# A change to a kernel

A Trainium2 kernel in raw Bass. Each change is traced through the code before it is run; then its result is given, and at the end why.

## The inputs

From the reference program:

~~~python
D_MODEL = 1024
BATCH = 1
SEQ = 1024
DEPTH = 1
D_MIX = D_MODEL
SSM_WIDTH = D_MIX // 2
SSM_GROUP = 16
SSM_GROUPS = SSM_WIDTH // SSM_GROUP
SSM_STATE = 64
MLA_HEADS = 4
QK_NOPE = 128
QK_ROPE = 64
QK_DIM = QK_NOPE + QK_ROPE
V_HEAD = 128
MLA_WIDTH = MLA_HEADS * V_HEAD
Q_LORA = 256
KV_LORA = 128
PLE_DIM = 256
ROPE_THETA = 10000.0
Q_BLOCK = 128
LN_EPS = 1e-5
RMS_EPS = 1e-6
DT_MIN = 1e-3
DT_MAX = 1e-1
MAX_POS_OFFSET = 4096
DEEPNORM_ALPHA = (2 * DEPTH) ** 0.25
DEEPNORM_BETA = (8 * DEPTH) ** -0.25
IN_SPLITS = (SSM_WIDTH, SSM_WIDTH, Q_LORA, KV_LORA, QK_ROPE, MLA_WIDTH)
D_IN = sum(IN_SPLITS)
IN_SPLIT_POINTS = tuple(int(v) for v in np.cumsum(IN_SPLITS)[:-1])
GRID_W = 64
HEAD_DIM = 64
N_HEADS_DIL = 8
N_HEADS_NA = 8
WIDTH_DIL = N_HEADS_DIL * HEAD_DIM
WIDTH_NA = N_HEADS_NA * HEAD_DIM
DIL_PATTERNS = ((128, 1), (512, 4), (2048, 16))
QUERY_BLOCK = 64
NA_ROWS_MAX = 8
NA_COLS = 16
T5_BUCKETS = 32
T5_MAX_DISTANCE = 1024
D_FF = 2816
CONV_WIDTH = 3
def setup_inputs(seed=0):
    out = dict(first_inputs(seed))
    for name, value in second_inputs(seed + 1).items():
        if name != "x":
            out[name + "_2"] = value
    return out
def setup_inputs(seed=0):
    import zlib
    import numpy as np
    out = dict(_drawn_inputs(seed))
    spreads = {}
    factors = {'a_re': 64.0,
     'a_im': 64.0,
     'log_dt': 64.0,
     'b_re': 64.0,
     'b_im': 64.0,
     'c_re': 64.0,
     'c_im': 64.0,
     'b_glu': 8.0,
     'q_norm_g': 8.0,
     'kv_norm_g': 8.0,
     'g_mix_2': 8.0,
     'g_ffn_2': 3.758,
     'conv_b_2': 8.0,
     'g_final_2': 2.704}
    for name, (base, spread) in spreads.items():
        noise = np.random.default_rng([zlib.crc32(name.encode()), seed]).standard_normal(out[name].shape)
        drawn = base * np.exp(spread * noise) if base else spread * noise
        out[name] = __import__('jax').numpy.asarray(drawn.astype(out[name].dtype))
    for name, factor in factors.items():
        out[name] = (out[name] * factor).astype(out[name].dtype)
    return out
~~~

## The kernel

This version passes the check below. Parts that the changes do not touch are left out, as marked.

~~~python
import math
from contextlib import ExitStack
import numpy as np
import concourse.bass as bass
from concourse import mybir
F32 = mybir.dt.float32
I32 = mybir.dt.int32
F32R = mybir.dt.float32r
ALU = mybir.AluOpType
ACT = mybir.ActivationFunctionType
P = 128
SEQ = 1024
D = 1024
FT = D // P
BANK = 512
PAGE = 1024
RING = 4
PAGES, FRONT = 50, 12
# ... lines 19 to 22 left out
PAIRS = GROUPS // 2
STEP = P // GC
# ... lines 25 to 28 left out
N_UP = 22
# ... lines 30 to 43 left out
def program(nc, t, out):
    with ExitStack() as ctx:
        sems = {}
        def S(name):
            if name not in sems:
                sems[name] = ctx.enter_context(nc.semaphore(name))
            return sems[name]
        front = ctx.enter_context(nc.sbuf_tensor("front", [P, FRONT * PAGE], F32))
        back = ctx.enter_context(nc.sbuf_tensor("back", [P, (PAGES - FRONT) * PAGE], F32))
        pages_at = nc.sbuf_base - PAGES * PAGE * 4
        def cols(a, b, parts=P):
            if b <= FRONT * PAGE:
                return front[0:parts, a:b]
            return back[0:parts, a - FRONT * PAGE:b - FRONT * PAGE]
        def rounded_pages(name, a, n):
            return [nc.alloc_sbuf_tensor_at(f"{name}_{k}", [P, PAGE], F32R, offset=pages_at + at * PAGE * 4)[:, :]
                    for k, at in enumerate(range(a, a + n) if isinstance(a, int) else a)]
        ps = ctx.enter_context(nc.psum_tensor("ps", [P, 8, BANK], F32))
        def sb(name, cols, dt=F32):
            return ctx.enter_context(nc.sbuf_tensor(f"sb_{name}", [P, cols], dt))
        def page(a, n=1, off=0):
            return cols(a * PAGE + off, (a + n) * PAGE + off)
        def pages(a, n):
            return page(a, n).rearrange("p (k t) -> p k t", k=n)
        def two(b):
            return ps[:, b:b + 2, :].rearrange("p a b -> p (a b)")
# ... lines 70 to 75 left out
        ada = sb("ada", 48)
# ... lines 77 to 139 left out
        VTR = pages(16, 4)
        MRG, GT = pages(20, FT), pages(38, 2)
        U2_G, P1_G, U3_G, S2_G = (cols(40 * PAGE + BANK * k, 40 * PAGE + BANK * (k + 1)) for k in range(4))
        ACTV, UPB, UPC = pages(20, 6), pages(38, 2), pages(18, 2)
        ACT_BACK = [42, 43, 44, 45, 46, 47, 48, 49, 28, 29, 30, 31, 26, 27, 18, 19]
# ... lines 145 to 151 stand in the diff
                 .rearrange("p (k t) -> p k t", k=FT) for n, a in (("h_high", 4), ("h_low", 42))]
        HH, HL = ([x[:, k, :] for k in range(FT)] for x in H_ALL)
        WR = rounded_pages("w_parts", 34, 4)
        WR_LAST = rounded_pages("w_parts_last", 42, 2)
        WR_1 = rounded_pages("w_parts_1", 36, 4)
        MH, ML = rounded_pages("mix_high", (15, 46, 48, 49, 42, 43, 44, 45), 8), \
            rounded_pages("mix_low", (16, 17, 18, 19, 24, 25, 26, 27), 8)
        UH, UL = rounded_pages("u_high", (12, 13, 14, 20, 21, 22, 23, 40), 8), \
            rounded_pages("u_low", (16, 17, 18, 19, 24, 25, 26, 27), 8)
        GATE_FIRST = rounded_pages("gate_first", 20, 2)
        AR = rounded_pages("ffn_parts", (32, 33, 40, 41, 12, 13, 14, 15), 8)
        WR_UP = rounded_pages("up_parts", (16, 17, 34, 36, 35, 37), 6)
        def rounded(name, a, n):
# ... lines 165 to 170 stand in the diff
        TG_HIGH = [of_half(rounded(f"tg_high{i}", a, 2)) for i, a in enumerate((26, 22, 12))] + \
# ... lines 172 to 177 stand in the diff
        T_LOW = [of_half(rounded(f"t_low{i}", a, 2)) for i, a in enumerate((30, 40, 14))] + \
            [quarter(rounded("t_low3", 42, 4).rearrange("p (k t) -> p k t", k=4), 0, 1)]
        BH = rounded_pages("branch_high", (12, 13, 14, 15, 32, 33, 40, 41), 8)
        BL = rounded_pages("branch_low", (28, 29, 30, 31, 16, 17, 18, 19), 8)
        WR_GATES = rounded_pages("gate_parts", (34, 36, 35, 37, 32, 33), 6)
        gate_spill = nc.dram_tensor("gates", (16, P, SEQ), F32, kind="Internal").ap()
        act_spill = nc.dram_tensor("activations", (16, P, SEQ), F32, kind="Internal").ap()
        x_spill = nc.dram_tensor("residual", (D, SEQ), F32, kind="Internal").ap()\
# ... lines 186 to 259 left out
        def attention_dve(dve, A, bufs, items, per_turn, turns, scale, before):
            SBUF, PTB = bufs
            n, step, used = len(items), 0, 0
            for what in steps_of(items, per_turn, turns):
# ... lines 264 to 266 left out
                if isinstance(what, str):
                    _, dst, times = turns[int(what)]
# ... lines 269 to 356 left out
        def dl_pe(pe):
            for u in range(DL_UNITS + DL_OUT):
                if u < DL_UNITS:
                    hp, b = divmod(u, 8)
                    first = dl_window(b)[0]
# ... lines 362 to 607 left out
        def spread_tiles(pe, x, bank=4):
# ... lines 609 to 612 left out
        def norm_pe(pe, N, kts, src, ones_, centered, T, ready=None, parts=FT):
# ... lines 614 to 626 left out
        ADDED = {"rms_ffn": 7, "final": 4}
# ... lines 628 to 630 left out
            return tiles_to("rms_ffn", 0) + SUMMED.index(N) + k - ADDED[N] + 1
        def square_act(act, N, k, src, T):
            if k - 2 >= ADDED[N]:
                act.wait_ge(S("norm_square_used"), summed_to(N, k - 2))
            elif k >= 2:
                act.wait_ge(S("tile_added"), added_to(N, k - 2))
            act.activation(T[k % 2], src(k), ACT.Square).then_inc(S("norm_square"), 1)
        def square_dve(dve, N, k, T):
            if k == 0:
                return
            dve.wait_ge(S("norm_square"), squares_to(N, k + 1))
            if k >= 2:
                dve.wait_ge(S("tile_added"), added_to(N, k - 1))
            dve.tensor_tensor(T[2], T[0] if k == 1 else T[2], T[k % 2], ALU.add).then_inc(S("tile_added"), 1)
# ... lines 645 to 660 left out
            return tiles_to("rms_ffn", 0) + 2 + h
# ... lines 662 to 730 left out
        def rstd_dve(dve, N, kts, src, centered, T, between=None):
# ... lines 732 to 804 left out
        B_V2 = B_QK1 + 16
        B_QK2 = B_V2 + 4
        B_MERGE = B_QK2 + 16
        B_WOUT2 = B_MERGE + 24
# ... lines 809 to 833 stand in the diff
        up_dve = [("t", 1), ("t", 2), ("t", 4), ("t", 3), ("left_v", 0), ("right_v", 0), ("left_g", 0), ("right_g", 0),
                  ("s1", 2), ("left_v", 1), ("right_v", 1), ("s4", 2), ("left_g", 1), ("right_g", 1), ("c11", 2),
                  ("s1", 3), ("c22", 2)]
        up_act = [("v", 0), ("g", 0), ("gelu", 0), ("v", 1), ("p1", 2), ("g", 1), ("u2", 2), ("gelu", 1), ("u3", 2)]
        for n_ in range(FIRST + 1, N_GATES + 1):
            gates_dve += [("s4", n_)] * (n_ < N_GATES) + [("c12", n_ - 1)]
            gates_act += [("c21", n_ - 1), ("g", n_ - 1)] + [("p1", n_)] * (n_ < N_GATES) + [("v", n_ - 1)]
            if n_ < N_GATES:
                gates_dve += [("c11", n_)] + [("s1", n_ + 1)] * (n_ + 1 < N_GATES) + [("c22", n_)]
                gates_act += [("u2", n_), ("u3", n_)]
        for n_ in range(FIRST + 1, N_UP + 1):
            up_dve += [("s4", n_)] * (n_ < N_UP) + [("left_g", n_ - 1), ("right_g", n_ - 1), ("c12", n_ - 1)] + \
                [("left_v", n_ - 1), ("right_v", n_ - 1)]
            up_act += [("c21", n_ - 1), ("g", n_ - 1)] + [("p1", n_)] * (n_ < N_UP) + [("gelu", n_ - 1), ("v", n_ - 1)]
# ... lines 848 to 871 stand in the diff
            at = kk % N_UP
            return ACTV[:, (16 + at) % 6, :] if at < 6 else page(ACT_BACK[at - 6])
        @block.sync
        def _(sp):
            def load(b, q, src, cols=PAGE):
                sp.dma_start(ring[:, b % RING, 0:cols], src).then_inc(S(f"w_landed{b % RING}"), 16)
            def loads(base, first, srcs):
                for j, (src, cols) in enumerate(srcs):
                    if not (isinstance(first, int) and first + j < RING):
                        sp.wait_ge(S("w_used"), first + (j - RING + 1))
                    load(base + j, None, src, cols)
            def tile_of(w, m):
                return (w[bass.ds(m, 1)].rearrange("a p n -> (a p) n"), w.shape[2])
# ... lines 885 to 895 left out
            loads(B_GLU, B_GLU, [tile_of(t["w_glu"], m) for m in range(2)])
            loads(B_PP, B_PP, [tile_of(t["w_pp"], m) for m in range(2)])
            def slot_free(b):
                o = b - RING
# ... lines 900 to 906 stand in the diff
            def stage(b0, per, its, srcs):
                for j, (src, cols) in enumerate(srcs(0)):
                    name, count = slot_free(b0 + j)
                    sp.wait_ge(S(name), count)
                    load(b0 + j, None, src, cols)
                if its > 1:
                    kinds = KINDS[b0 - B_WOUT:b0 - B_WOUT + per]
                    more = {"w_split": kinds.count("split"), "raw_used": kinds.count("raw")}
                    with sp.Fori(1, its) as i:
                        for j, (src, cols) in enumerate(srcs(i)):
                            name, count = slot_free(b0 + per + j)
                            sp.wait_ge(S(name), i * more[name] + (count - more[name]))
                            load(b0 + j, None, src, cols)
# ... lines 920 to 944 left out
            for hp in range(4):
                if hp >= 2:
                    sp.wait_ge(S("na_scores_read"), 16 * (hp - 1))
                for i in range(2):
                    for r in range(16):
                        first = min(max(r - 4, 0), 8)
# ... lines 951 to 976 left out
            sp.wait_ge(S("tile_done"), GATES.done(N_GATES - 1, 5))
# ... lines 978 to 982 left out
            first_gates(1)
            for m in range(4, 8):
                branch_block(m)
# ... lines 986 to 992 stand in the diff
                if 4 <= n < 20:
                    sp.wait_ge(S("ffn_ready"), n - 3)
                    sp.wait_ge(S("spilled"), 32 + 16 * (n - 4))
# ... lines 996 to 1011 left out
        def _(pool):
# ... lines 1013 to 1059 left out
            for k in range(4):
# ... lines 1061 to 1063 left out
                pool.tensor_tensor(ML[k], GS[:, k, :], MH[k].bitcast(F32), ALU.subtract).then_inc(S("gs_split"), 1)
            pool.wait_ge(S("mla_out"), 32)
            pool.dma_start(PT_IN, t["pT"].rearrange("(k p) t -> p k t", p=P)).then_inc(S("p_landed"), 16)
            def split(b, i=0, per=0):
                n, more = nth(b), KINDS[b - B_WOUT:b - B_WOUT + per].count("split")
                pool.wait_ge(S(f"w_landed{b % RING}"), i * (16 * per // RING) + 16 * (b // RING + 1))
# ... lines 1070 to 1075 stand in the diff
                    pool.wait_ge(S("tile_done"), UP.all_done() - 4 + 2 * (b - B_DOWN))
                elif b == B_DOWN + N_UP - 1:
                    pool.wait_ge(S("ffn_split"), N_UP + 8)
                elif b >= B_DOWN + 2:
                    pool.wait_ge(S("down_used"), 2 * (b - B_DOWN) - 2)
                raw = ring[:, b % RING, :]
                parts = WR_1 if b < B_V1 else WR if b < B_DOWN + N_UP - 1 else [None, WR_LAST[0], None, WR_LAST[1]]
# ... lines 1083 to 1085 left out
                pool.tensor_tensor(parts[2 + n % 2], raw, parts[n % 2].bitcast(F32),
                                   ALU.subtract).then_inc(S("w_split"), 1)
            def split_stage(b0, per, its):
                kinds = KINDS[b0 - B_WOUT:b0 - B_WOUT + per]
                for j in range(per):
                    if kinds[j] == "split":
                        split(b0 + j)
                if its > 1:
                    with pool.Fori(1, its) as i:
                        for j in range(per):
                            if kinds[j] == "split":
                                split(b0 + j, i, per)
# ... lines 1098 to 1135 left out
            def split_sums(X, free):
                split0 = parts_before(X)
                for s, (n, p) in enumerate(X.order):
                    parts, src = block_parts(X, s), block_weights(X, n, p)
                    pool.wait_ge(S("w_high"), split0 + s + 1)
                    pool.tensor_tensor(parts[:, BANK:], src, parts[:, 0:BANK].bitcast(F32), ALU.subtract)\
                        .then_inc(S("w_split"), 1)
                    if p == 1:
                        a11, a21, a22, s2 = (block_weights(X, n, x) for x in (1, 5, 4, 6))
                        second = X.base + 2 * n + 1
# ... lines 1146 to 1160 stand in the diff
            for b in range(B_DOWN, B_DOWN + N_UP):
                split(b)
        @block.scalar
        def _(act):
# ... lines 1165 to 1185 left out
            def z(tile, dst, func):
                act.wait_ge(S("z_tile"), tile + 1)
                src = two(2 * (tile % 2))
                if tile < 4:
                    dst = dst.rearrange("p (s n) -> p n s", s=STEP)
# ... lines 1191 to 1282 left out
            def high(k, ready, count, src):
                act.wait_ge(S(ready), count)
                act.activation(HH[k], src[:, k, :], ACT.Copy).then_inc(S("h_high"), 1)
# ... lines 1286 to 1336 left out
            for j in range(2):
                act.wait_ge(S("dil_v_tiles"), j + 1)
                act.activation(DVT[:, j, :], two(2 * j), ACT.Copy).then_inc(S("dil_v_act"), 1)
# ... lines 1340 to 1345 left out
                    .then_inc(S("na_v_act"), 1)
            qk_tiles("na", 40)
            na_act(act)
            def part_high(X, s):
# ... lines 1350 to 1355 stand in the diff
                b = X.base + 2 * n + (p == 4)
# ... lines 1357 to 1363 stand in the diff
            def partial(X, n, p, dst, before):
                act.wait_ge(S("tile_done"), X.done(n, p))
                if before:
                    act.wait_ge(S("block_dve"), before)
                act.activation(dst, ps[:, up_bank(n), :], ACT.Copy).then_inc(S("block_act"), 1)
            def gate_whole(i):
                act.wait_ge(S("tile_done"), i + 1)
                if i >= 2:
                    act.wait_ge(S("gates_out"), 32)
                act.activation(GT[:, i % 2, :], two(2 * i), ACT.Sigmoid).then_inc(S("block_act"), 1)
# ... lines 1374 to 1377 left out
                act.wait_ge(S("tile_done"), GATES.done(n, 4))
# ... lines 1379 to 1399 left out
            for s in range(1, n_parts + 1):
                n, p = GATES.order[s - 1]
                first, last = n == FIRST, n == N_GATES - 1
# ... lines 1403 to 1418 left out
                if last and p in (7, 5):
                    act.wait_ge(S("tile_done"), GATES.done(n, 7))
                    for k in range(2):
                        branch_high(k + (2 if p == 5 else 0))
# ... lines 1423 to 1437 stand in the diff
                act.wait_ge(S("norm_scaled"), tiles_to("rms_ffn", k + 1))
                act.activation(HH[k], HV2[:, k, :], ACT.Identity, scale=gains[:, 8 + k:9 + k], bias=ada[:, 24 + k:25 + k])\
                    .then_inc(S("h_high"), 1)
            for k in range(FT):
                act.activation(HV2[:, k, :], HV2[:, k, :], ACT.Identity, scale=gains[:, 8 + k:9 + k],
                               bias=ada[:, 24 + k:25 + k]).then_inc(S("norm_ready"), 1)
# ... lines 1444 to 1472 left out
                act.wait_ge(S("tile_done"), UP_TILE + half + 1)
# ... lines 1474 to 1483 left out
            act.wait_ge(S("tile_done"), UP_TILE + 3)
# ... lines 1485 to 1510 left out
                        act.wait_ge(S("tile_done"), UP_TILE + 4)
# ... lines 1512 to 1517 left out
                    act.wait_ge(S("tile_done"), UP.done(n, 6))
# ... lines 1519 to 1522 left out
            act.wait_ge(S("tile_done"), UP.all_done())
            act.wait_ge(S("spilled"), 32 + 16 * 16)
            def bring_back(g):
                first, n = BACK_GROUPS[g]
# ... lines 1527 to 1546 left out
        def _(dve):
# ... lines 1548 to 1659 left out
            while m < CHUNKS:
                t1 = page(28, 1).rearrange("p (q n) -> p q n", q=PAIRS)[:, :, 0:m]
                t2 = page(29, 1).rearrange("p (q n) -> p q n", q=PAIRS)[:, :, 0:m]
# ... lines 1663 to 1811 left out
                dve.tensor_tensor(HL[k], H4[:, k % 4, :], HH[k].bitcast(F32), ALU.subtract).then_inc(S("h_split"), 1)
# ... lines 1813 to 1819 left out
            def low(base, src, ready=None, tiles=range(FT)):
                for k in tiles:
                    if ready:
                        ready(k)
                    dve.wait_ge(S("h_high"), base + k + 1)
                    dve.tensor_tensor(HL[k], src(k), HH[k].bitcast(F32), ALU.subtract)\
                        .then_inc(S("h_split"), 1)
# ... lines 1827 to 1840 left out
            na_dve(dve)
            dve.wait_ge(S("ada_read"), 5)
            tt(ada[:, 32:48], ada_raw[:, 32:48], VV("b_ada")[:, 32:48], ALU.add)
            link(dve.scalar_tensor_tensor(gains[:, 8:16], ada[:, 32:40], 1.0, VV("g_ffn"), ALU.add, ALU.mult))
# ... lines 1845 to 1856 stand in the diff
                dve.wait_ge(S("block_act"), X.act[given, n])
                dve.tensor_tensor(out_[:, t * BANK:(t + 1) * BANK], ps[:, up_bank(n) + (1 if p == 2 else 2), :],
                                  part, ALU.add).then_inc(S("block_dve"), 1)
            def gate_t(i, x, terms):
                for j, (op, y) in enumerate(terms):
                    dve.tensor_tensor(TG_SUM[i - 1], x if j == 0 else TG_SUM[i - 1], y.bitcast(F32), op)\
                        .then_inc(S("block_dve"), 1)
                    dve.wait_ge(S("block_dve"), GATES.dve[f"t{i}", j])
            def gate_t_low(at, i):
                dve.wait_ge(S("h_high"), FT + at)
# ... lines 1867 to 1879 left out
            dve.wait_ge(S("tile_done"), 1)
# ... lines 1881 to 1883 left out
            dve.wait_ge(S("tile_done"), 4)
# ... lines 1885 to 1891 left out
            for n in range(FIRST + 1, N_GATES):
# ... lines 1893 to 1899 left out
                    branch_low(0)
                c_sum(GATES, n, 5, GT[:, 1, :], 1, U3_G, "u3")
            branch_low(1)
# ... lines 1903 to 1909 stand in the diff
                dve.wait_ge(S("branch_tile"), m + 1)
                dve.tensor_tensor(a, a, two(bank), ALU.mult).then_inc(S("branch_read"), 1)
# ... lines 1912 to 1925 stand in the diff
            def t_sum(i, dst, a, b):
                dve.tensor_tensor(dst, a, b, ALU.subtract).then_inc(S("block_dve"), 1)
                dve.wait_ge(S("block_dve"), UP.dve["t", i])
            def t_low(i):
                dve.wait_ge(S("h_high"), H_UP + i)
                dve.tensor_tensor(T_LOW[i - 1], T_SUM[i - 1] if i < 4 else quarter(HV2, 1, 0),
                                  T_HIGH[i - 1].bitcast(F32), ALU.subtract).then_inc(S("h_split"), 1)
# ... lines 1933 to 1969 left out
            for n in range(FIRST + 1, N_UP):
# ... lines 1971 to 1978 left out
                else:
                    dve.wait_ge(S("tile_done"), UP.done(n, 7))
# ... lines 1981 to 1986 left out
            c_sum(UP, N_UP - 1, 3, UPC[:, 0, :], 1, U2_, "u2")
            taps(N_UP - 1, 0, UPC[:, 0, :])
            activated(N_UP - 1)
# ... lines 1990 to 1996 stand in the diff
                                                 ALU.mult, ALU.add).then_inc(S("x4_ready"), 1)
                if N_UP + 4 <= kk < N_UP + 8:
                    square_dve(dve, "final", kk - N_UP - 4, TEMPS_4)
# ... lines 2000 to 2017 left out
        def _(pe):
# ... lines 2019 to 2073 left out
            def tile3(bank, slot, give_back=None, waits=None, between=None, step=None):
                ready = None if waits is None else lambda k: pe.wait_ge(S("h_split"), waits + k + 1)
                return products(bank, WR[slot], WR[2 + slot], HH, HL, give_back, ready, None, between, step)
# ... lines 2077 to 2162 left out
            pe.sem_inc(S("w_used"), 1)
# ... lines 2164 to 2172 left out
            pe.sem_inc(S("w_used"), 1)
# ... lines 2174 to 2183 left out
            pe.sem_inc(S("w_used"), 1)
# ... lines 2185 to 2195 left out
                    pe.sem_inc(S("w_used"), 1)
# ... lines 2197 to 2210 left out
                    pe.sem_inc(S("w_used"), 1)
# ... lines 2212 to 2258 left out
            def values_turned(A, s):
                if A == "na":
                    src, bank = lambda j: VTR[:, j, s * P:(s + 1) * P], 5 + s % 2
                else:
                    bank = 5 + s % 3
                    if s < 8:
                        src = lambda j: DVT[:, j, :].rearrange("p (i x r) -> p r i x", i=2, r=4)[:, s // 2, s % 2, :]
                    else:
                        first = P * (s - 7) - 64 if s < 15 else (0, 1, 6, 7)[s - 15] * P
# ... lines 2268 to 2280 left out
                    tile3(2 * (m % 2), n % 2, "w_used" if m else None,
                          between=(lambda: ada_column(a0 + m - 1, "raw_used")) if m else None)\
# ... lines 2283 to 2323 left out
                pe.sem_inc(S("w_used"), 1)
# ... lines 2325 to 2337 left out
            def block_input(X, p, k):
                if p < 4:
                    t_ = slice(BANK, PAGE) if p == 3 else slice(0, BANK)
# ... lines 2341 to 2343 left out
            def block_products(X, inputs, free):
                for s, (n, p) in enumerate(X.order):
# ... lines 2346 to 2361 left out
                    parts = block_parts(X, s)
                    for k in range(4):
                        high, low = block_input(X, p, k)
                        for q, (at, x) in enumerate(((0, high), (0, low), (BANK, high))):
                            mm = pe.matmul(o, parts[:, at + k * P:at + (k + 1) * P], x,
                                           start=p in (1, 2, 5) and k == 0 and q == 0, stop=k == 3 and q == 2,
                                           skip_group_check=True)
                    mm.then_inc(S("tile_done"), 1)
# ... lines 2370 to 2375 left out
                    mm = tile3(2 * i, n % 2, "w_used")
                else:
                    mm = products(0, *GATE_FIRST, HH, HL)
                mm.then_inc(S("tile_done"), 1)
            pe.wait_ge(S("tile_done"), 4)
            pe.sem_inc(S("w_used"), 1)
            block_products(GATES, {7: FT + 1, 6: FT + 2, 5: FT + 3, 4: FT + 4},
                           ("block_act", (GATES.act["s", 1], GATES.act["s", 3])))
            for m in range(8):
                n, bank = nth(B_MERGE + 2 * N_GATES + m), 4 * (m % 2)
# ... lines 2386 to 2391 left out
                for k in range(FT):
                    if m == 0:
                        pe.wait_ge(S("h_split"), H_BRANCH + k + 1)
                    for q, (w_, x_) in enumerate(((0, BH), (0, BL), (2, BH))):
                        for nt in range(2):
                            mm = pe.matmul(ps[:, bank + k // 4 * 2 + nt, :], WR[n % 2 + w_][:, k * P:(k + 1) * P],
                                           x_[k][:, nt * BANK:(nt + 1) * BANK],
                                           start=k % 4 == 0 and q == 0, stop=k % 4 == 3 and q == 2)
                            if m and k == 0 and q == 0 and nt == 0:
                                mm.then_inc(S("w_used"), 1)
                mm.then_inc(S("branch_tile"), 1)
# ... lines 2403 to 2423 stand in the diff
                    for m in range(2):
                        n = nth(B_UP + m)
                        pe.wait_ge(S("w_split"), n + 1)
                        for k in range(FT):
                            pe.wait_ge(S("h_split" if late else "h_high"), H_FFN + k + 1)
# ... lines 2429 to 2436 left out
                            mm.then_inc(S("tile_done"), 1)
# ... lines 2438 to 2442 left out
                tile3(4 + 2 * half, n % 2, "w_used").then_inc(S("tile_done"), 1)
            block_products(UP, {5: H_UP + 1, 6: H_UP + 2, 7: H_UP + 3, 4: H_UP + 4},
                           ("block_dve", (UP.dve["right_g", 0], UP.dve["right_g", 1])))
            order = [(0, (0, 1)), (1, (0, 1)), (0, (2, 3)), (1, (2, 3))] + [(kk, range(4)) for kk in range(2, 2 * N_UP - 4)]
            def down(kk, m, halves):
                k, n = kk % N_UP, nth(B_DOWN + kk // 2)
                parts = WR if kk < 2 * N_UP - 2 else [None, WR_LAST[0], None, WR_LAST[1]]
# ... lines 2450 to 2484 left out
def kernel(**inputs):
# ... lines 2486 to 2494 left out
    def cols(v):
        return v.reshape(-1, P).T
# ... lines 2497 to 2559 left out
        "w_out_2": tiled(g["w_out_2"][0]),
# ... lines 2561 to 2574 left out
~~~

## The check

Each version is built for the chip and then run in the instruction-level simulator with its race detector on. The run must end, and the outputs must be finite and agree with the reference within bounds. A version can fail by a data race, a semaphore race, a deadlock, NaN or inf, wrong values, a read of memory that it has not written, or a refusal by the build. The simulator fills memory that was never written with NaN and refuses most reads of bytes that still belong to an earlier tile.

## Change 1, to the kernel above

~~~diff
--- before.py
+++ after.py
@@ -145,7 +145,7 @@
         BACK_GROUPS = ((0, 4), (4, 4), (8, 4), (12, 2), (14, 2))
         U2_, P1_, U3_, S2_ = (cols(26 * PAGE + BANK * k, 26 * PAGE + BANK * (k + 1)) for k in range(4))
         TEMPS_4 = (page(38), page(39), page(16))
-        TEMPS_5 = (page(28), page(29), page(30))
+        TEMPS_5 = (page(39), page(40), page(41))
         HV, HV2, H4 = pages(24, FT), pages(20, FT), pages(16, 4)
         X3, X4 = pages(12, FT), pages(4, FT)
         H_ALL = [nc.alloc_sbuf_tensor_at(n, [P, FT * PAGE], F32R, offset=pages_at + a * PAGE * 4)[:, :]
@@ -165,6 +165,8 @@
             return nc.alloc_sbuf_tensor_at(name, [P, n * PAGE], F32R, offset=pages_at + a * PAGE * 4)[:, :]
         def quarter(view, k, t):
             return view[:, 4 * k:4 * k + 4, t * BANK:(t + 1) * BANK]
+        def half_of_page(a, i):
+            return cols(a * PAGE + i * BANK, a * PAGE + (i + 1) * BANK)
         def of_half(x):
             return x.rearrange("p (k t) -> p k t", k=4)
         TG_SUM = [of_half(page(a, 2)) for a in (20, 24, 14)] + [quarter(pages(42, 4), 0, 1)]
@@ -172,6 +174,11 @@
             [quarter(rounded("tg_high3", 4, 4).rearrange("p (k t) -> p k t", k=4), 0, 1)]
         TG_LOW = [of_half(rounded(f"tg_low{i}", a, 2)) for i, a in enumerate((20, 24, 14))] + \
             [quarter(rounded("tg_low3", 42, 4).rearrange("p (k t) -> p k t", k=4), 0, 1)]
+        WR_OUT = rounded_pages("out_parts", (34, 36, 35, 37, 32, 33), 6)
+        MRG_R = nc.alloc_sbuf_tensor_at("merged_parts", [P, FT * PAGE], F32R, offset=pages_at + 20 * PAGE * 4)[:, :]\
+            .rearrange("p (k t) -> p k t", k=FT)
+        OUT_T2, OUT_T3 = (of_half(rounded(f"out_t{i}", a, 2)) for i, a in ((2, 28), (3, 30)))
+        S2_OUT = [half_of_page(38, i) for i in range(2)]
         T_SUM = [of_half(page(a, 2)) for a in (30, 40, 14)]
         T_HIGH = [of_half(rounded(f"t_high{i}", a, 2)) for i, a in enumerate((28, 32, 12))] + \
             [quarter(rounded("t_high3", 4, 4).rearrange("p (k t) -> p k t", k=4), 0, 1)]
@@ -809,25 +816,36 @@
         B_UP = B_WOUT2 + 8
         B_DOWN = B_UP + 2 * N_UP
         KINDS = ["split", "raw"] * 16 + (["split"] * 4 + ["split", "raw"] * 8) * 2 + \
-            ["split"] * 4 + ["summed"] * 12 + ["split"] * (8 + 8 + 4) + ["summed"] * (2 * N_UP - 4) + ["split"] * N_UP
+            ["split"] * 4 + ["summed"] * 12 + ["split"] * 8 + ["summed"] * 8 + ["split"] * 4 + ["summed"] * (2 * N_UP - 4) + ["split"] * N_UP
         assert len(KINDS) == B_DOWN + N_UP - B_WOUT
         FIRST, N_GATES = 2, 8
         class Blocks:
-            def __init__(self, base, end, tile0, sum0, dve, dve0, act, act0):
-                self.base, self.end, self.order = base, end, []
-                for n in range(FIRST, end):
-                    self.order += [(n, p) for p in (1, 6, 2, 7, 5, 4)]
-                    if n > FIRST:
-                        self.order.insert(-5, (n - 1, 3))
-                self.order.append((end - 1, 3))
+            def __init__(self, base, first, order, tile0, sum0, dve, dve0, act, act0):
+                self.base, self.first, self.order = base, first, order
                 self.at = {x: i for i, x in enumerate(self.order)}
-                self.tiles, self.sums = tile0 + 2 * FIRST, sum0
+                self.tiles, self.sums = tile0 + 2 * first, sum0
                 self.dve = {x: dve0 + i + 1 for i, x in enumerate(dve)}
                 self.act = {x: act0 + i + 1 for i, x in enumerate(act)}
             def done(self, n, p):
                 return self.tiles + self.at[n, p] + 1
             def all_done(self):
                 return self.tiles + len(self.order)
+        def in_turn(end):
+            order = []
+            for n in range(FIRST, end):
+                order += [(n, p) for p in (1, 6, 2, 7, 5, 4)]
+                if n > FIRST:
+                    order.insert(-5, (n - 1, 3))
+            return order + [(end - 1, 3)]
+        OUT_ORDER = [(n, p) for g in (0, 2) for p in (1, 2, 5, 6, 7, 4, 3) for n in (g, g + 1)]
+        out_dve = [("t1", k) for k in range(4)] + [(x, k) for k in range(4, 7) for x in ("t3", "t2", "t4")] + \
+            [("s1", 0), ("s1", 1)] + [(x, 7) for x in ("t3", "t2", "t4")] + \
+            [(x, n) for x in ("p1", "s4", "b", "c22", "u2", "u3") for n in (0, 1)] + [("s1", 2), ("s1", 3)] + \
+            [(x, n) for x in ("c21", "c12") for n in (0, 1)] + \
+            [(x, n) for x in ("p1", "s4", "b", "c22", "u2", "u3", "c21", "c12") for n in (2, 3)]
+        OUT_PARTS = [x for k in range(4) for x in (("b", k), ("t1", k))] + [("b", k) for k in range(4, 8)] + \
+            [("t2", 0), ("t3", 0), ("t4", 0)]
+        OUT_TILES = (1, 3, 0, 2, 5, 7, 4, 6)
         gates_dve = [("t3", i) for i in range(3)] + [("t2", i) for i in range(2)] + [("t1", i) for i in range(3)] + \
             [("s1", 2)] + [("t4", i) for i in range(3)] + [("s4", 2), ("c11", 2), ("s1", 3), ("c22", 2)]
         gates_act = [("s", i) for i in range(4)] + [(x, 2) for x in ("p1", "u2", "u3")]
@@ -848,24 +866,30 @@
             if n_ < N_UP:
                 up_dve += [("c11", n_)] + [("s1", n_ + 1)] * (n_ + 1 < N_UP) + [("c22", n_)]
                 up_act += [("u2", n_), ("u3", n_)]
-        GATES = Blocks(B_MERGE, N_GATES, 0, 0, gates_dve, 0, gates_act, 0)
-        UP = Blocks(B_UP, N_UP, GATES.all_done(), 2 * (N_GATES - FIRST), up_dve, len(gates_dve), up_act, len(gates_act))
-        UP_TILE = GATES.all_done()
-        H_BRANCH, H_MERGED, H_FFN, H_UP = FT + 4, 2 * FT + 4, 3 * FT + 4, 4 * FT + 4
+        GATES = Blocks(B_MERGE, FIRST, in_turn(N_GATES), 0, 0, gates_dve, 0, gates_act, 0)
+        OUT = Blocks(B_WOUT2, 0, OUT_ORDER, GATES.all_done(), 2 * (N_GATES - FIRST), out_dve, len(gates_dve), (), 0)
+        UP = Blocks(B_UP, FIRST, in_turn(N_UP), OUT.all_done(), OUT.sums + 8, up_dve, len(gates_dve) + len(out_dve),
+                    up_act, len(gates_act))
+        UP_TILE = OUT.all_done()
+        H_BRANCH, H_MERGED = FT + 4, 2 * FT + 4
+        H_FFN = H_MERGED + len(OUT_PARTS)
+        H_UP = H_FFN + FT
+        OUT_PART = {x: H_MERGED + i + 1 for i, x in enumerate(OUT_PARTS)}
         def whole(b):
             return KINDS[:b - B_WOUT].count(KINDS[b - B_WOUT])
         def nth(b):
-            return whole(b) + len(GATES.order) * (b >= B_MERGE + 2 * N_GATES) + len(UP.order) * (b >= B_DOWN)
+            return whole(b) + len(GATES.order) * (b >= B_MERGE + 2 * N_GATES) + len(OUT.order) * (b >= B_UP) + \
+                len(UP.order) * (b >= B_DOWN)
         def parts_before(X):
-            return nth(X.base + 2 * FIRST - 1) + 1
+            return nth(X.base + 2 * X.first - 1) + 1
         def centred_up(n, h):
             return UP.act["vg"[h], n]
         def block_weights(X, n, p):
             a, b = (ring[:, (X.base + 2 * n + j) % RING, :] for j in range(2))
             return {1: a[:, 0:BANK], 7: a[:, 0:BANK], 2: a[:, BANK:], 3: a[:, BANK:],
-                    5: b[:, 0:BANK], 4: b[:, BANK:], 6: S2_ if X is UP else S2_G}[p]
+                    5: b[:, 0:BANK], 4: b[:, BANK:], 6: S2_ if X is UP else S2_G if X is GATES else S2_OUT[n % 2]}[p]
         def block_parts(X, s):
-            return (WR_UP if X is UP else WR_GATES)[s % 6]
+            return (WR_UP if X is UP else WR_GATES if X is GATES else WR_OUT)[s % 6]
         def up_bank(n):
             return 4 * (n % 2)
         def act_at(kk):
@@ -900,7 +924,7 @@
                 if o < B_WOUT:
                     return "w_used", o + 1
                 if KINDS[o - B_WOUT] == "summed":
-                    X = UP if o >= B_UP else GATES
+                    X = UP if o >= B_UP else OUT if o >= B_WOUT2 else GATES
                     n, half = divmod(o - X.base, 2)
                     return "w_split", parts_before(X) + X.at[n, 4 if half else 3] + 1
                 return ("w_split" if KINDS[o - B_WOUT] == "split" else "raw_used"), nth(o) + 1
@@ -986,7 +1010,8 @@
                 second_gate(m - 2)
             second_gate(6)
             second_gate(7)
-            stage(B_WOUT2, 4, 2, lambda i: [tile_of(t["w_out_2"], i * 4 + j) for j in range(4)])
+            for m in range(FT):
+                stage(B_WOUT2 + m, 1, 1, lambda i: [tile_of(t["w_out_2"], m)])
             stage(B_UP, 4, 1, lambda i: [tile_of(t["w_up"], j) for j in range(4)])
             for n in range(FIRST, N_UP):
                 stage(B_UP + 2 * n, 2, 1, lambda i: [tile_of(t["w_up"], 2 * n + j) for j in range(2)])
@@ -1070,6 +1095,8 @@
                 if (n >= 2 or per) and b < B_DOWN:
                     if 0 <= b - B_MERGE - 2 * N_GATES < 2:
                         pool.wait_ge(S("tile_done"), GATES.all_done() - 4 + 2 * (b - B_MERGE - 2 * N_GATES))
+                    elif B_UP <= b < B_UP + 2:
+                        pool.wait_ge(S("tile_done"), OUT.all_done() - 2 + 2 * (b - B_UP))
                     else:
                         pool.wait_ge(S("w_used"), i * more + (B_WOUT + whole(b) - 1))
                 elif B_DOWN <= b < B_DOWN + 2:
@@ -1146,15 +1173,18 @@
                         pool.wait_ge(S(f"w_landed{second % RING}"), 16 * (second // RING + 1))
                         pool.wait_ge(S("w_split"), split0 + s + 1)
                         pool.tensor_tensor(a11, a11, a21, ALU.subtract).then_inc(S("block_sum"), 1)
-                        pool.wait_ge(S("block_sum"), X.sums + 2 * (n - FIRST) + 1)
-                        pool.wait_ge(S("block_dve"), X.dve["s4", n - 1] if n > FIRST else free)
+                        pool.wait_ge(S("block_sum"), X.sums + 2 * (n - X.first) + 1)
+                        if X is OUT:
+                            pool.wait_ge(*((S("gate_used"), 7) if n < 2 else (S("block_dve"), X.dve["s4", n - 2])))
+                        else:
+                            pool.wait_ge(S("block_dve"), X.dve["s4", n - 1] if n > FIRST else free)
                         pool.tensor_tensor(s2, a22, a11, ALU.subtract).then_inc(S("block_sum"), 1)
             for b in range(1, 4):
                 split(B_MERGE + b)
             split_sums(GATES, 1)
             for b in range(8):
                 split(B_MERGE + 2 * N_GATES + b)
-            split_stage(B_WOUT2, 4, 2)
+            split_sums(OUT, None)
             for b in range(4):
                 split(B_UP + b)
             split_sums(UP, UP.dve["t", 3])
@@ -1350,6 +1380,8 @@
                 n, p = X.order[s]
                 if s >= 6:
                     act.wait_ge(S("tile_done"), X.tiles + s - 5)
+                elif X is OUT:
+                    act.wait_ge(S("branch_tile"), 7 if s < 2 else 8)
                 elif X is GATES or s >= 2:
                     early = s < 2 if X is GATES else s < 4
                     act.wait_ge(S("tile_done"), X.tiles - (1 if early else 0))
@@ -1357,7 +1389,7 @@
                 if p in (1, 2, 4):
                     act.wait_ge(S(f"w_landed{b % RING}"), 16 * (b // RING + 1))
                 elif p in (6, 7):
-                    act.wait_ge(S("block_sum"), X.sums + 2 * (n - FIRST) + (1 if p == 7 else 2))
+                    act.wait_ge(S("block_sum"), X.sums + 2 * (n - X.first) + (1 if p == 7 else 2))
                 else:
                     act.wait_ge(S("block_dve"), X.dve["s4" if p == 3 else "s1", n])
                 act.activation(block_parts(X, s)[:, 0:BANK], block_weights(X, n, p), ACT.Copy).then_inc(S("w_high"), 1)
@@ -1423,15 +1455,41 @@
             act.wait_ge(S("tile_done"), GATES.all_done())
             for k in range(4, FT):
                 branch_high(k)
-            for k in range(FT - 1):
+            for k in range(4):
+                act.wait_ge(S("gate_used"), k + 1)
+                act.activation(HH[k][:, 0:BANK], MRG[:, k, 0:BANK], ACT.Copy).then_inc(S("h_high"), 1)
+                act.wait_ge(S("block_dve"), OUT.dve["t1", k])
+                act.activation(HH[k][:, BANK:], MRG[:, k, 0:BANK], ACT.Copy).then_inc(S("h_high"), 1)
+            for k in range(4, 7):
                 high(k, "gate_used", k + 1, MRG)
+            act.wait_ge(S("w_split"), parts_before(OUT))
+            part_high(OUT, 0)
+            part_high(OUT, 1)
             act.wait_ge(S("branch_tile"), 8)
-            act.dma_start(X3, x_spill).then_inc(S("back"), 16)
-            high(FT - 1, "gate_used", FT, MRG)
+            for i in range(2):
+                act.dma_start(X3[:, 4 * i:4 * i + 4, :], x_spill[:, 4 * i:4 * i + 4, :]).then_inc(S("back"), 16)
+            part_high(OUT, 2)
+            part_high(OUT, 3)
+            high(7, "gate_used", 8, MRG)
+            part_high(OUT, 4)
+            act.wait_ge(S("block_dve"), OUT.dve["t4", 7])
+            act.activation(OUT_T2, quarter(MRG, 1, 1), ACT.Copy).then_inc(S("h_high"), 1)
+            part_high(OUT, 5)
+            act.activation(OUT_T3, quarter(MRG, 0, 1), ACT.Copy).then_inc(S("h_high"), 1)
+            part_high(OUT, 6)
+            act.activation(quarter(MRG_R, 0, 0), quarter(MRG, 1, 0), ACT.Copy).then_inc(S("h_high"), 1)
             act.wait_ge(S("gains_made"), 2)
-            for k in range(FT):
+            squares = 0
+            for s in range(7, len(OUT.order) + 4):
+                if s < len(OUT.order):
+                    part_high(OUT, s)
+                if s >= 21 and squares < 4:
+                    act.wait_ge(S("x3_ready"), squares + 1)
+                    square_act(act, "rms_ffn", squares, lambda k: X3[:, OUT_TILES[k], :], TEMPS_5)
+                    squares += 1
+            for k in range(squares, FT):
                 act.wait_ge(S("x3_ready"), k + 1)
-                square_act(act, "rms_ffn", k, lambda k: X3[:, k, :], TEMPS_5)
+                square_act(act, "rms_ffn", k, lambda k: X3[:, OUT_TILES[k], :], TEMPS_5)
             act.dma_start(x_spill, X3).then_inc(S("spilled"), 16)
             root_act(act, "rms_ffn", TEMPS_5, 1)
             for k in range(FT):
@@ -1845,12 +1903,12 @@
             dve.sem_inc(S("gains_made"), 1)
             def sum_1(X, n):
                 a21, a22 = block_weights(X, n, 5), block_weights(X, n, 4)
-                dve.wait_ge(S("block_sum"), X.sums + 2 * (n - FIRST) + 1)
+                dve.wait_ge(S("block_sum"), X.sums + 2 * (n - X.first) + 1)
                 dve.tensor_tensor(a21, a21, a22, ALU.add).then_inc(S("block_dve"), 1)
             def sum_4(X, n):
                 a12, s2 = block_weights(X, n, 2), block_weights(X, n, 6)
                 dve.wait_ge(S("w_split"), parts_before(X) + X.at[n, 2] + 1)
-                dve.wait_ge(S("block_sum"), X.sums + 2 * (n - FIRST) + 2)
+                dve.wait_ge(S("block_sum"), X.sums + 2 * (n - X.first) + 2)
                 dve.tensor_tensor(a12, a12, s2, ALU.subtract).then_inc(S("block_dve"), 1)
             def c_sum(X, n, p, out_, t, part, given):
                 dve.wait_ge(S("tile_done"), X.done(n, p))
@@ -1903,7 +1961,22 @@
             c_sum(GATES, N_GATES - 1, 3, GT[:, 0, :], 1, U2_G, "u2")
             for k in range(2, FT):
                 branch_low(k)
-            for m in range(FT):
+            def out_low(what, dst, src, high):
+                dve.wait_ge(S("h_high"), OUT_PART[what])
+                dve.tensor_tensor(dst, src, high.bitcast(F32), ALU.subtract).then_inc(S("h_split"), 1)
+            def out_t(what, dst, a, b):
+                dve.tensor_tensor(dst, a, b, ALU.subtract).then_inc(S("block_dve"), 1)
+                dve.wait_ge(S("block_dve"), OUT.dve[what])
+            def out_sum(n, p, what, tile, t):
+                dve.wait_ge(S("tile_done"), OUT.done(n, p))
+                m, bank = 2 * n + tile, up_bank(n) + {1: 0, 6: 0, 7: 0, 4: 0, 2: 1, 5: 2, 3: 2}[p]
+                x = X3[:, m, t * BANK:(t + 1) * BANK]
+                dve.scalar_tensor_tensor(x, ps[:, bank, :], ada[:, 16 + m:17 + m], x, ALU.mult, ALU.add)\
+                    .then_inc(S("block_dve"), 1)
+                if what in ("c21", "c12"):
+                    dve.wait_ge(S("block_dve"), OUT.dve[what, n])
+                    dve.sem_inc(S("x3_ready"), 1)
+            def merged(m):
                 a, b, bank = MRG[:, m, :], GT[:, m % 2, :], 4 * (m % 2)
                 dve.wait_ge(S(f"landed{m // 4}"), 32)
                 dve.wait_ge(S(f"landed{2 + m % 2}"), 16 + 16 * (m // 2 + 1))
@@ -1912,14 +1985,54 @@
                 dve.tensor_tensor(b, b, two(bank + 2), ALU.mult).then_inc(S("branch_read"), 1)
                 dve.wait_ge(S("branch_read"), 2 * m + 2)
                 dve.tensor_tensor(a, a, b, ALU.add).then_inc(S("gate_used"), 1)
-                low(H_MERGED, lambda k: MRG[:, k, :], tiles=(m,))
-            dve.wait_ge(S("back"), 16)
-            for m in range(FT):
-                dve.wait_ge(S("wo2_tile"), m + 1)
-                dve.scalar_tensor_tensor(X3[:, m, :], two(2 * (m % 2)), ada[:, 16 + m:17 + m], X3[:, m, :],
-                                         ALU.mult, ALU.add).then_inc(S("x3_ready"), 1)
-                if m < ADDED["rms_ffn"]:
-                    square_dve(dve, "rms_ffn", m, TEMPS_5)
+            def quarter_t1_low(k):
+                out_low(("t1", k), HL[k][:, BANK:], MRG[:, k, 0:BANK], HH[k][:, BANK:])
+            def later_sums(k):
+                b11, b12 = MRG[:, k - 4, 0:BANK], MRG[:, k - 4, BANK:]
+                b21, b22 = MRG[:, k, 0:BANK], MRG[:, k, BANK:]
+                out_t(("t3", k), b12, b22, b12)
+                out_t(("t2", k), b22, b22, b11)
+                out_t(("t4", k), b21, b21, b22)
+            for k in range(4):
+                merged(k)
+                if k:
+                    quarter_t1_low(k - 1)
+                out_low(("b", k), HL[k][:, 0:BANK], MRG[:, k, 0:BANK], HH[k][:, 0:BANK])
+                out_t(("t1", k), MRG[:, k, 0:BANK], MRG[:, k, BANK:], MRG[:, k, 0:BANK])
+            for k in range(4, FT):
+                if k == 7:
+                    sum_1(OUT, 0)
+                    sum_1(OUT, 1)
+                merged(k)
+                if k == 4:
+                    quarter_t1_low(3)
+                out_low(("b", k), HL[k], MRG[:, k, :], HH[k])
+                later_sums(k)
+            out_low(("t2", 0), quarter(MRG_R, 1, 1), quarter(MRG, 1, 1), OUT_T2)
+            out_low(("t3", 0), quarter(MRG_R, 0, 1), quarter(MRG, 0, 1), OUT_T3)
+            dve.wait_ge(S("back"), 32)
+            for n in range(2):
+                out_sum(n, 1, "p1", 0, 0)
+            out_low(("t4", 0), quarter(MRG_R, 1, 0), quarter(MRG, 1, 0), quarter(MRG_R, 0, 0))
+            for g in (0, 2):
+                if g:
+                    for n in (g, g + 1):
+                        out_sum(n, 1, "p1", 0, 0)
+                for n in (g, g + 1):
+                    sum_4(OUT, n)
+                for p, what, tile, t in ((2, "b", 0, 0), (5, "c22", 1, 1), (6, "u2", 0, 1), (7, "u3", 1, 1)):
+                    for n in (g, g + 1):
+                        out_sum(n, p, what, tile, t)
+                if g == 0:
+                    sum_1(OUT, 2)
+                    sum_1(OUT, 3)
+                ready = 0
+                for p, what, tile, t in ((4, "c21", 1, 0), (3, "c12", 0, 1)):
+                    for n in (g, g + 1):
+                        out_sum(n, p, what, tile, t)
+                        if 2 * g + ready < ADDED["rms_ffn"]:
+                            square_dve(dve, "rms_ffn", 2 * g + ready, TEMPS_5)
+                        ready += 1
             dve.wait_ge(S("x3_ready"), 8)
             norm_dve(dve, "rms_ffn", FT, lambda k: X3[:, k, :], lambda k: HV2[:, k, :], False, TEMPS_5)
             low(H_FFN, lambda k: HV2[:, k, :], lambda k: dve.wait_ge(S("norm_ready"), tiles_to("rms_ffn", k + 1)))
@@ -1990,7 +2103,7 @@
             for kk in range(4, 2 * N_UP):
                 if kk == N_UP + 1:
                     dve.wait_ge(S("down_used"), N_UP)
-                    dve.wait_ge(S("back"), 32)
+                    dve.wait_ge(S("back"), 48)
                     for j in range(4):
                         x = X4[:, j, :]
                         dve.scalar_tensor_tensor(x, two(2 * j), ada[:, 40 + j:41 + j], x,
@@ -2403,21 +2516,36 @@
             pe.wait_ge(S("branch_tile"), 8)
             pe.sem_inc(S("w_used"), 1)
             pe.wait_ge(S("branch_read"), 14)
-            def wo2_body(i):
-                first = isinstance(i, int) and i == 0
-                for j in range(4):
-                    n = nth(B_WOUT2 + j)
-                    pe.wait_ge(S("w_split"), i * 4 + (n + 1))
-                    if not (first and j < 2):
-                        pe.wait_ge(S("x3_ready"), i * 4 + (j - 1))
-                    start = first and j == 0
-                    tile3(2 * (j % 2), n % 2, None if start else "w_used", H_MERGED if start else None)\
-                        .then_inc(S("wo2_tile"), 1)
-            wo2_body(0)
-            with pe.Fori(1, 2) as i:
-                wo2_body(i)
-            pe.wait_ge(S("wo2_tile"), 8)
-            pe.sem_inc(S("w_used"), 1)
+            def out_input(p, k):
+                if p < 4:
+                    t_ = slice(BANK, PAGE) if p == 3 else slice(0, BANK)
+                    return [x[k if p == 1 else 4 + k][:, t_] for x in (HH, HL)]
+                if p == 5:
+                    return HH[k][:, BANK:], HL[k][:, BANK:]
+                if p == 4:
+                    return MRG_R[:, k, 0:BANK], MRG_R[:, 4 + k, 0:BANK]
+                return (OUT_T2[:, k, :], MRG_R[:, 4 + k, BANK:]) if p == 6 else (OUT_T3[:, k, :], MRG_R[:, k, BANK:])
+            for s, (n, p) in enumerate(OUT.order):
+                pe.wait_ge(S("w_split"), parts_before(OUT) + s + 1)
+                given = {6: ("p1", n), 7: ("u2", n), 4: ("u3", n), 3: ("c22", n),
+                         1: ("c21", n - 2), 2: ("b", n - 2), 5: ("c12", n - 2)}[p]
+                if given[1] >= 0:
+                    pe.wait_ge(S("block_dve"), OUT.dve[given])
+                o = ps[:, up_bank(n) + {1: 0, 6: 0, 7: 0, 4: 0, 2: 1, 5: 2, 3: 2}[p], :]
+                parts = block_parts(OUT, s)
+                if n == 1 and p == 1:
+                    pe.wait_ge(S("branch_read"), 16)
+                for k in range(4):
+                    if n == 0:
+                        part = {1: ("b", k), 2: ("b", 4 + k), 3: ("b", 4 + k), 5: ("t1", k),
+                                6: ("t2", 0), 7: ("t3", 0), 4: ("t4", 0)}[p]
+                        pe.wait_ge(S("h_split"), OUT_PART[part])
+                    high, low = out_input(p, k)
+                    for q, (at, x) in enumerate(((0, high), (0, low), (BANK, high))):
+                        mm = pe.matmul(o, parts[:, at + k * P:at + (k + 1) * P], x,
+                                       start=p in (1, 2, 5) and k == 0 and q == 0, stop=k == 3 and q == 2,
+                                       skip_group_check=True)
+                mm.then_inc(S("tile_done"), 1)
             sum_pe(pe, "rms_ffn", TEMPS_5)
             def up_first():
                 for late in (False, True):
~~~

### Trace

1. Hunks in order.
- TEMPS_5 moves to pages 39-41. New WR_OUT (pages 34,36,35,37,32,33), MRG_R (pages 20-27), OUT_T2/OUT_T3 (28-31), S2_OUT (halves of page 38).
- KINDS makes the 8 w_out_2 blocks "summed". `Blocks` takes an order; OUT has 28 products. The counts of tile_done, block_dve, block_sum, h_high and h_split shift.
- sync: slot_free knows OUT; w_out_2 loads go block by block.
- pool: new wait for B_UP splits; `split_sums(OUT, None)`.
- scalar: part_high for OUT, HH/T copies, two X3 loads on "back", squares interleaved.
- vector: out_low, out_t, out_sum, merged; "back" becomes 32, then 48.
- tensor: wo2_body becomes 28 products in banks 0,1,2 and 4,5,6.

2. Counts. Splits before the branch blocks number 16+24+4 = 44, and GATES.order has 6*7 = 42, so branch m has n = 86+m and m=7 has n=93. `parts_before(OUT)` is 94. B_UP has nth 52+42+28 = 122, even, so its first split writes pages 34/36. The last products s=24..27 use 34,36,35,37; the wait `OUT.all_done() - 2 + 2 * (b - B_UP)` frees 34/36 after s=25 and 35/37 after s=27. w_used loses the 7+1 increments of the old body, and `whole` falls by 8. These agree.

3. Page reuse. Does part_high(OUT,0) overwrite live branch weights? Pages 34/36 are the even pair; branch m=7 is odd (35/37), and `7 if s < 2 else 8` waits for m=6. Pages 32,33,40,41 and 28-31 hold BH/BL until branch_tile 8, which scalar awaits before part_high(2). S2_OUT shares page 38 with GT[:,0]; its last use is merged(6), and Pool waits `S("gate_used"), 7`. TEMPS_5[0] on page 39 is first written after x3_ready 1, past merged(7). All closed.

4. Arithmetic. Pool makes a11 = a11-a21 and s2 = a22-a11. Vector makes T1 = b12-b11, T3 = b22-b12, T2 = b22-T1, and b21-T2, the sign that lets P4 be added. Bank 0 goes P1, U2, U3, C21; bank 1 is P2; bank 2 is P5 then P5+P3. X3 receives P1+P2 in (tile 0, t 0), U2+P5+P3 in (0,1), P5+U3 in (1,1), and C21 in (1,0). The values are right if the additions happen in sequence.

5. h_high is b0,t1_0,...,b3,t1_3,b4..b7,t2,t3,t4. h_split has the same order, since quarter_t1_low(k-1) comes before b(k), and quarter_t1_low(3) before b(4). T1's bytes are overwritten by `quarter(MRG_R, 0, 0)` only after `OUT.dve["t4", 7]`, when T2 and the T1 lows are done.

6. Deadlock? sum_1(OUT,1), before merged(7), needs Pool's s=1, which needs scalar's part_high(1), branch_tile 7 and gate_used 7; merged(6) supplies the last. Later, square_dve(1) needs scalar's square after part_high(22), which needs tile s=16, whose given is ("b",0), already issued. Square 3 needs part_high(24), hence s=18, given ("c12",0), already issued. No cycle. Block 4 reloads block 0's slot after the low of (0,3), s=12; closed.

7. "back": both halves are awaited at the full 32, so an early engine increment of one DMA cannot stand in for the other. The X4 wait rises to 48 by the same 16.

8. PSUM. n=0 starts after branch_read 14 and n=1 after 16. Reuse by n+2 waits on c21, b and c12. Does sum_pe collide with the late read of bank 6 by out_sum(3,3)? tile_added reaches its last value at k=6, before that read, while the old products used only banks 0-3. The banks and waits of sum_pe are in left-out lines; this remains open.

9. X3 accumulation on vector. out_sum reads and writes `x`:
`dve.scalar_tensor_tensor(x, ps[:, bank, :], ada[:, 16 + m:17 + m], x, ALU.mult, ALU.add)`
It waits on itself only `if what in ("c21", "c12")`. Each quadrant takes two or more of these, so does a wait separate every pair?
- c22 then u3, both (tile 1, t 1): u3 waits for product 7, and PE waits `7: ("u2", n)` before it. u2's block_dve count lies above c22's, so this pair is ordered.
- u2 then c12, both (0,1): c21 of the same n comes between and waits for its own block_dve, above u2. Ordered.
- p1 then b, both (tile 0, t 0): b waits `OUT.done(n, 2)`. For n=0 that is s=2, whose given is ("b",-2), so none. PE consults p1 only at s=6 (`6: ("p1", n)`).

10. Is p1 to b closed by something between them? For g=0 vector issues p1(0), p1(1), out_low t4, sum_4(0), sum_4(1), b(0). out_low waits for h_high from a scalar copy gated by t4(7), issued before p1. sum_4 waits for w_split of (n,2) and for block_sum; Pool's s2 for n<2 waits for gate_used 7. None depends on p1. For g=2, b(2) needs s=16, given ("b",0), and s2 for n=2 waits for s4(0); again nothing after p1(2).

11. So b reads and rewrites X3 bytes that p1 wrote, with no semaphore between. The Trainium skill, in its Vector engine page, says that the pipeline flush does not make a same-engine read after a write safe and that a semaphore does; it also says that one intervening vector op removed the stale reads it measured. Four instructions intervene, so stale values are unlikely, but the ordering is not established by a wait. Elsewhere such chains wait on themselves: `dve.wait_ge(S("block_dve"), GATES.dve[f"t{i}", j])`, branch_read in merged, and tile_added in square_dve.

12. Other operands: vector and scalar read PSUM as fp32, no Pool operand is in PSUM, and F32R parts are written under F32R names by scalar and vector before PE reads them. No refusal appears.

13. Weighing: counts, arithmetic and progress hold. The missing link p1 to b exists on every schedule for all four n, and is met when b(0) runs. Bank 6 against sum_pe is only possible. Values would probably be right, so the forecast is a report of a data race on X3, with some chance that the detector accepts vector's queue order.

Verdict before the run: it fails with a data race (chance of passing: 42 in 100).

### Result

The version failed with a data race.

~~~text
RaceCondition: Single-core race (core 0)
READ(back) without proper synchronization with prior op WRITE(back) which is DVE instruction #1126, but this READ is only synchronized with DVE instructions through #1123.
Prior Instruction I-7239 : DVE TensorScalarPtr wait:S[tile_done]>=47 out=[dt.float32@back_set:[[38912, 128], [1, 512]]] in=[dt.float32@ps_set:[[4096, 128], [1, 512]], dt.float32@sb_ada_set+16:[[48, 128], [1, 1]], dt.float32@back_set:[[38912, 128], [1, 512]]] op0=AluOpType.mult reverse0=False op1=AluOpType.add reverse1=False apply_transpose=False is_tensor_scalar_addr=False is_scalar_tensor_tensor=True is_tensor_tensor_scan=False negate_second_output=False  update:S[block_dve]++1
Current Instruction I-7251 : DVE TensorScalarPtr wait:S[tile_done]>=49 out=[dt.float32@back_set:[[38912, 128], [1, 512]]] in=[dt.float32@ps_set+512:[[4096, 128], [1, 512]], dt.float32@sb_ada_set+16:[[48, 128], [1, 1]], dt.float32@back_set:[[38912, 128], [1, 512]]] op0=AluOpType.mult reverse0=False op1=AluOpType.add reverse1=False apply_transpose=False is_tensor_scalar_addr=False is_scalar_tensor_tensor=True is_tensor_tensor_scan=False negate_second_output=False  update:S[block_dve]++1
~~~

## Trying a fix

Steps 9 to 11 found this. The write #1126, released by tile_done 47, is p1(0) from bank 0; the read, released by 49, is b(0) from bank 1, on X3 tile 0. DVE is synchronized only through #1123. All four n need a wait for p1 before b.

~~~diff
--- before.py
+++ after.py
@@ -1970,4 +1970,6 @@
             def out_sum(n, p, what, tile, t):
                 dve.wait_ge(S("tile_done"), OUT.done(n, p))
+                if p == 2:
+                    dve.wait_ge(S("block_dve"), OUT.dve["p1", n])
                 m, bank = 2 * n + tile, up_bank(n) + {1: 0, 6: 0, 7: 0, 4: 0, 2: 1, 5: 2, 3: 2}[p]
                 x = X3[:, m, t * BANK:(t + 1) * BANK]
~~~

The added wait reaches the completion count of p1 for the same n, and p1 is always issued earlier on the vector engine, so it cannot deadlock or shift a count. The later pairs on each X3 quadrant are ordered through u2 or c21. The remaining risk is a fault that this one hid, chiefly the left-out PSUM banks and waits of sum_pe against the late read of bank 6. Chance of passing: 72 in 100.

The patched version passed the check.

The pass confirms that the missing wait from "p1" to "b" was the fault; the patched version was not run on a chip. The patch cures it and leaves every product and count as it was. It only makes "b" wait for the completion of "p1" of the same n. The forecast's "later pairs on each X3 quadrant" is false for (tile 1, t 0), which takes only "c21", and (tile 0, t 0) has no pair beyond the one that the patch orders. Its worry about sum_pe was a guess at left-out lines.

## Why change 1 failed

The rule comes from the message: a vector read needs a wait or an explicit drain behind the earlier vector write of its bytes; queue order is not counted. Before the change each X3 tile took one add, so no two of these adds touched the same bytes.

Harm on a chip is unclear. The Trainium skill's Vector engine page says the flush does not make such a read safe, yet one intervening op removed the stale reads measured; here three or four intervene.

The trace in hindsight. The forecast before the run was right. Steps 9 to 11 decided it by finding that nothing waits for "p1" before "b".

Step 9, "Each quadrant takes two or more of these", is false for (tile 1, t 0): only "c21" is added there, as step 4 has it. The three pairs that step 9 then checks are all the pairs there are.

Step 11, "Four instructions intervene", holds only for n=0 and 1. For n=2 there are three, p1(3), sum_4(2) and sum_4(3); for n=3 there are also three, sum_4(2), sum_4(3) and b(2).

Step 12, "written under F32R names by scalar and vector", is false as a full list: Pool writes the low halves of the weight parts, through `parts[:, BANK:]` in split_sums.

Step 8's doubt about bank 6 rested on left-out lines. The patched version keeps those accesses and passed, so the check raised nothing there; the chip stays open. The same pass shows no deadlock and no refusal by the build.

To carry over. When a change splits one accumulation into several in-place adds on the vector engine, check for each pair on the same bytes that a semaphore chain or an explicit drain orders the later read after the earlier write; a wait for the next matmul counts only if the chain that leads to that matmul's completion waited for the earlier add, or for a later vector instruction's count that implies it, as the wait for "u2" covers "c22" here.
